# A change to a kernel

A Trainium2 kernel in raw Bass. Each change is traced through the code before it is run; then its result is given, and at the end why.

## The inputs

From the reference program:

~~~python
D_MODEL = 1024
BATCH = 1
SEQ = 256
DEPTH = 2
DEC_BATCH = 8
DEC_SEQ = 8
PAST_LEN = 1024
PAGE_SIZE = 128
N_A_LAYERS = DEPTH // 2
N_B_LAYERS = DEPTH - N_A_LAYERS
CONV_WIDTH = 31
CONV_STATE = CONV_WIDTH - 1
N_HEADS = 8
QK_NOPE = 128
QK_ROPE = 64
V_HEAD = 128
KV_LORA = 256
Q_LORA = 512
ROPE_BASE = 10000.0
Q_BLOCK = 128
SCORE_SCALE = (QK_NOPE + QK_ROPE) ** -0.5
N_EXPERTS = 16
N_GROUPS = 4
EXPERTS_PER_GROUP = N_EXPERTS // N_GROUPS
TOP_K = 2
D_EXPERT = 512
ALPHA = (2 * DEPTH) ** 0.25
BETA = (8 * DEPTH) ** -0.25
LN_EPS = 1e-5
RMS_EPS = 1e-6
kernel_name = 'yoco_conformer_mla_groupmoe_step'
_drawn_inputs = setup_inputs
def setup_inputs(seed: int = 0) -> dict:
    key = jax.random.key(seed)
    ks = jax.random.split(key, 40)
    counter = iter(range(40))
    def nrm(shape, scale):
        return jax.random.normal(ks[next(counter)], shape, jnp.float32) * scale
    n_pages = PAST_LEN // PAGE_SIZE
    n_used = DEC_BATCH * n_pages
    n_pool = (n_used * 5) // 4
    d, f, e = D_MODEL, D_EXPERT, N_EXPERTS
    return {
        'x_prompt': nrm((BATCH, SEQ, d), 1.0),
        'x_sample': nrm((DEC_BATCH, DEC_SEQ, d), 1.0),
        'state_conv': nrm((N_A_LAYERS, DEC_BATCH, CONV_STATE, d), 0.5),
        'cache_ckv': nrm((n_pool, PAGE_SIZE, KV_LORA), 1.0),
        'cache_kpe': nrm((n_pool, PAGE_SIZE, QK_ROPE), 1.0),
        'page_table': jax.random.permutation(ks[next(counter)], n_pool)[:n_used].reshape(DEC_BATCH, n_pages).astype(jnp.int32),
        'a_w_pw1': nrm((N_A_LAYERS, d, 2 * d), d ** -0.5),
        'a_b_pw1': nrm((N_A_LAYERS, 2 * d), 0.02),
        'a_w_dw': nrm((N_A_LAYERS, CONV_WIDTH, d), CONV_WIDTH ** -0.5),
        'a_b_dw': nrm((N_A_LAYERS, d), 0.02),
        'a_g_cn': 1.0 + nrm((N_A_LAYERS, d), 0.02),
        'a_b_cn': nrm((N_A_LAYERS, d), 0.02),
        'a_w_pw2': nrm((N_A_LAYERS, d, d), BETA * d ** -0.5),
        'a_b_pw2': nrm((N_A_LAYERS, d), 0.02),
        'ln_mix_g': 1.0 + nrm((DEPTH, d), 0.02),
        'ln_mix_b': nrm((DEPTH, d), 0.02),
        'ln_ffn_g': 1.0 + nrm((DEPTH, d), 0.02),
        'ln_ffn_b': nrm((DEPTH, d), 0.02),
        'b_w_dq': nrm((N_B_LAYERS, d, Q_LORA), d ** -0.5),
        'b_g_q': 1.0 + nrm((N_B_LAYERS, Q_LORA), 0.02),
        'b_w_uq': nrm((N_B_LAYERS, Q_LORA, N_HEADS, QK_NOPE + QK_ROPE), Q_LORA ** -0.5),
        'b_w_o': nrm((N_B_LAYERS, N_HEADS * V_HEAD, d), BETA * (N_HEADS * V_HEAD) ** -0.5),
        's_w_dkv': nrm((d, KV_LORA), d ** -0.5),
        's_g_kv': 1.0 + nrm((KV_LORA,), 0.02),
        's_w_kr': nrm((d, QK_ROPE), d ** -0.5),
        's_w_uk': nrm((KV_LORA, N_HEADS, QK_NOPE), KV_LORA ** -0.5),
        's_w_uv': nrm((KV_LORA, N_HEADS, V_HEAD), BETA * KV_LORA ** -0.5),
        'r_w': nrm((d, e), d ** -0.5),
        'r_b': nrm((e,), 0.01),
        'e_w1': nrm((DEPTH, e, d, f), d ** -0.5),
        'e_w3': nrm((DEPTH, e, d, f), d ** -0.5),
        'e_w2': nrm((DEPTH, e, f, d), BETA * f ** -0.5),
    }
def setup_inputs(seed=0):
    import zlib
    import numpy as np
    out = dict(_drawn_inputs(seed))
    spreads = {}
    factors = {'cache_ckv': 4.538,
     'cache_kpe': 2.935,
     'a_g_cn': 2.797,
     'a_b_cn': 8.0,
     'b_g_q': 8.0,
     's_g_kv': 2.723}
    for name, (base, spread) in spreads.items():
        noise = np.random.default_rng([zlib.crc32(name.encode()), seed]).standard_normal(out[name].shape)
        drawn = base * np.exp(spread * noise) if base else spread * noise
        out[name] = jnp.asarray(drawn.astype(out[name].dtype))
    for name, factor in factors.items():
        out[name] = (out[name] * factor).astype(out[name].dtype)
    return out
~~~

## The kernel

This version passes the check below. Parts that the changes do not touch are left out, as marked.

~~~python
from contextlib import ExitStack
import numpy as np
import concourse.bass as bass
from concourse import mybir
F32 = mybir.dt.float32
I32 = mybir.dt.int32
ALU = mybir.AluOpType
ACT = mybir.ActivationFunctionType
AX = mybir.AxisListType
P = 128
D = 1024
KD = D // P
SEQ, DB, DS = 256, 8, 8
NS = DB * DS
T = SEQ + NS
TILES = [(0, 128), (128, 128), (256, 64)]
# ... lines 17 to 20 left out
NH, NOPE, ROPE, VH = 8, 128, 64, 128
KV, QR = 256, 512
# ... lines 23 to 25 left out
NPOOL = 80
SCALE = float((NOPE + ROPE) ** -0.5)
E, NG, EG, FE = 16, 4, 4, 512
DEPTH = 2
# ... lines 30 to 36 stand in the diff
R_WIDE = R_IOTA + T + 4
def tables():
    i = np.arange(P)
    ident = np.eye(P, dtype=np.float32)
    before = (i[:, None] < i[None, :]).astype(np.float32)
# ... lines 42 to 49 left out
    for n, (t0, m) in enumerate(TILES):
# ... lines 51 to 66 left out
    route = np.zeros((P, R_WIDE), np.float32)
    route[:, R_ORDER:R_ORDER + 3 * NG] = NG - np.arange(3 * NG) % NG
    route[:, R_IOTA:R_WIDE] = np.arange(T + 4)
    route[:, R_EXP:R_EXP + E] = np.arange(E)
    for n, (t0, m) in enumerate(TILES):
        route[:, R_TOK + n] = t0 + i - T
    route[:, R_TRASH] = T + i % C
    return dict(c_ident=ident, c_before=before, c_rope_T=rope_T, c_rope_tok=rope_tok, c_swap=swap,
                c_causal=causal, c_own=own, c_route=route)
def trunk_step(nc, a):
    VECS = [("a_b_pw1", 16), ("a_b_dw", 8), ("a_g_cn", 8), ("a_b_cn", 8), ("b_g_q", 4)]
    NVEC = sum(n for _, n in VECS)
    MISC = 9 * 16
# ... lines 80 to 86 stand in the diff
    ctx = ExitStack()
    with ctx:
        def sb(name, shape, dt=F32):
            return ctx.enter_context(nc.sbuf_tensor(name, shape, dt))
        def sem(name):
            return ctx.enter_context(nc.semaphore(name))
        def part(buf, at, *dims):
            n = int(np.prod(dims))
            v = buf[:, at:at + n]
            if len(dims) == 2:
                v = v.rearrange("p (a b) -> p a b", a=dims[0])
            elif len(dims) == 3:
                v = v.rearrange("p (a b c) -> p a b c", a=dims[0], b=dims[1])
            elif len(dims) == 4:
                v = v.rearrange("p (a b c d) -> p a b c d", a=dims[0], b=dims[1], c=dims[2])
            return v
        x_rows = [nc.dram_tensor(f"x_rows{l}", [ROWS, D], F32).ap() for l in range(DEPTH)]
        u_rows = [nc.dram_tensor(f"u_rows{s}", [P, WC + 4], F32).ap() for s in range(2)]
        w13 = [sb(f"w13_{s}", [P, 2 * KD * FE]) for s in range(2)]
        w2 = [sb(f"w2_{s}", [P, 4 * D]) for s in range(2)]
        dbuf = sb("dbuf", [P, 16384])
        x_tok = sb("x_tok", [P, 3, D])
        xT_buf = sb("xT", [P, KD * T])
        xT = part(xT_buf, 0, KD, T)
        ln_gb = sb("ln_gb", [P, 2 * D])
        ln_g, ln_b = part(ln_gb, 0, D), part(ln_gb, D, D)
        ident = sb("ident", [P, P])
        ones = sb("ones", [P, P])
        before = sb("before", [P, P])
        eps = sb("eps", [P, 1])
        spare2 = sb("spare2", [1, 16])
        spare = sb("spare", [1, 5])
        vec_T = sb("vec_T", [P, 48])
        dw_T = sb("dw_T", [P, KD, CW])
        rw = sb("rw", [P, KD, E])
        rb = sb("rb", [P, 3, E])
        route = sb("route", [P, R_WIDE])
# ... lines 124 to 130 stand in the diff
        ukT_buf = sb("ukT", [P, NH * KV])
        ukT = part(ukT_buf, 0, NH, KV)
        B = [ctx.enter_context(nc.psum_tensor(f"bank{i}", [P, 512], F32))[:, :] for i in range(2)]
        wide = ctx.enter_context(nc.psum_tensor("wide", [P, 1024], F32))
        B += [wide[:, 0:512], wide[:, 512:1024]]
        wide2 = ctx.enter_context(nc.psum_tensor("wide2", [P, 1024], F32))
        B += [wide2[:, 0:512], wide2[:, 512:1024]]
        B += [ctx.enter_context(nc.psum_tensor(f"bank{i}", [P, 512], F32))[:, :] for i in range(6, 8)]
        TURN, UP, DOWN = B[0], B[1], B[6]
        TOTAL = [[wide[:, 0:512], wide[:, 512:1024]], [wide2[:, 0:512], wide2[:, 512:1024]],
                 [B[7][0:C], B[7][C:2 * C]]]
        TOTAL_ROWS = [[wide[:, :]], [wide2[:, :]], TOTAL[2]]
        pw1 = [part(dbuf, s * 2048, KD, 2, P) for s in range(2)]
        pw2 = part(dbuf, 4096, KD, D)
        b_out = part(dbuf, 12288, D)
        dw_rows = part(dbuf, 13312, D)
# ... lines 147 to 152 left out
        state = part(w13[1], KD * EXT, 2, D)
        u_last = part(w2[1], 0, 2, D)
# ... lines 155 to 159 left out
        pT = sb("pT", [P, 384])
        zeros = pT[:, 0:SEQ]
        tap_w = [part(ukT_buf, s * 1024, GROUPS, STEPS, 32) for s in range(2)]
        tap_col = part(dbuf, 13904, KD, GROUPS, STEPS)
        pick32 = sb("pick32", [P, 32])
        terms = part(ln_gb, 0, NS, CW)
        W13 = [[[part(w, (n * KD + k) * FE, FE) for k in range(KD)] for n in range(2)] for w in w13]
        W2 = [[part(w, k * D, D) for k in range(4)] for w in w2]
        third_w1, third_w3a = part(dbuf, 0, KD, FE), part(dbuf, 4096, 5, FE)
        third_w3b, third_w2b = part(xT_buf, 0, 3, FE), part(xT_buf, 3 * FE, 1, D)
        third_w2a = x_tok[:]
        W13 += [[[third_w1[:, k] for k in range(KD)],
                 [third_w3a[:, k] if k < 5 else third_w3b[:, k - 5] for k in range(KD)]]]
# ... lines 173 to 191 stand in the diff
        aff, sel, masked = rt
        pair_sum = part(dbuf, R0 + 144, 3 * NG, 6)
        small = [part(dbuf, R0 + 216 + 12 * n, 12) for n in range(6)]
        top8 = part(dbuf, R0 + 288, 3, 8)
        oh = part(dbuf, R0 + 312, 2, 3, E)
        picked = part(dbuf, R0 + 408, 2, 3, E)
        mask = part(dbuf, R0 + 504, 3, E)
# ... lines 199 to 209 stand in the diff
        wuq = part(dbuf, 6656, 4, NH * (NOPE + ROPE))
        wuk = part(dbuf, 12800, 2, NH * NOPE)
        r1 = w13[1]
        q_peT = part(r1, 0, 4, T)
# ... lines 214 to 230 left out
        causal = sb("causal", [P, 384])
        sm = sb("sm", [P, 2, 8])
# ... lines 233 to 272 left out
        r_logit, r_aff, r_product, r_onehot, idx_ready, cnt_set = (
            sem(n) for n in ("r_logit", "r_aff", "r_product", "r_onehot", "idx_ready", "cnt_set"))
# ... lines 275 to 286 left out
        m_idx, m_xg, m_hot, m_hotc, m_turned, m_copied, m_up, m_act, m_hid, m_ht, m_htc, m_down, m_y = (
            sem("more_" + n) for n in ("idx", "xg", "hot", "hotc", "turned", "copied", "up", "act", "hid", "ht", "htc", "down",
# ... lines 289 to 318 left out
        def sp_program(sp):
            sp.dma_start(ident[:], a["c_ident"]).then_inc(ld_ident, 16)
# ... lines 321 to 324 left out
            def load_pw1(j, s):
                for h in range(2):
                    sp.dma_start(pw1[s][:, :, h], w1v[:, :, h, bass.ts(j, P)]).then_inc(pw1_ready[s], 16)
# ... lines 328 to 353 left out
            def load_13(l, e, s):
                for n in range(2):
                    sp.dma_start(part(w13[s], n * KD * FE, KD, FE), w13_rows(l, n, e)).then_inc(w13_ready[s], 16)
            def load_2(l, e, s):
                sp.dma_start(part(w2[s], 0, 4, D), w2_rows(l, e)).then_inc(w2_ready[s], 16)
            def third_dbuf(l, n):
                rows = w13_rows(l, n, 2)
                sp.dma_start(third_w3a if n else third_w1, rows[:, 0:5] if n else rows).then_inc(w13_ready[2], 16)
# ... lines 362 to 369 left out
            def load_over(l, e, s, old):
                served = sp.value_load(rounds[0:1, 2, bass.ds(old, 1)], min_val=1, max_val=ROUNDS_MAX + 1)
                sp.wait_ge(up_done, old + (E * l + 1))
                sp.wait_ge(m_up, served)
                load_13(l, e, s)
                sp.wait_ge(down_done, old + (E * l + 1))
                sp.wait_ge(m_down, served)
# ... lines 377 to 406 left out
        def pool_program(pool):
            nc.gpsimd.memset(eps[:], LN_EPS)
            nc.gpsimd.memset(rms_eps[:], RMS_EPS).then_inc(m_down, 1)
            nc.gpsimd.memset(spare[:], 0.0).then_inc(m_up, 1)
            nc.gpsimd.memset(spare2[:], 0.0).then_inc(m_turned, 1)
# ... lines 412 to 415 left out
            for i in range(3):
                pool.dma_start(rb[:, i], a["r_b"].unsqueeze(0).broadcast_to([P, E])).then_inc(ld_misc, 16)
            pool.dma_start(b_out, a["a_b_pw2"].broadcast_to([P, D])).then_inc(ld_misc, 16)
            pool.dma_start(before[:], a["c_before"]).then_inc(ld_misc, 16)
            pool.dma_start(route[:], a["c_route"]).then_inc(ld_misc, 16)
# ... lines 421 to 423 left out
            for rows in x_rows:
                pool.dma_start(rows[T:ROWS].rearrange("r (h c) -> r h c", h=4),
                               zeros[0:C].unsqueeze(1).to_broadcast([C, 4, SEQ])).then_inc(trash_set, 16)
# ... lines 427 to 429 left out
            for n, (t0, m) in enumerate(TILES):
                nc.gpsimd.tensor_scalar(x_tok[0:m, n], x_tok[0:m, n], ALPHA, None, ALU.mult).then_inc(x_scaled, 1)
            for n, (t0, m) in enumerate(TILES):
                pool.wait_ge(x_scaled, n + 1)
                nc.gpsimd.tensor_tensor(x_tok[0:m, n], x_tok[0:m, n], b_out[0:m], ALU.add).then_inc(x_scaled, 1)
# ... lines 435 to 440 left out
            for p in range(DB // 2):
                with pool.Fori(0, 2 * NPG // 4) as it:
                    page = [pool.value_load(pages[0:1, bass.ds(it * 4 + p * 2 * NPG + n, 1)], min_val=0,
                                            max_val=NPOOL - 1) for n in range(4)]
                    for n in range(4):
                        src = a["cache_kpe"][bass.ds(page[n], 1)].rearrange("o p r -> p (o r)")
                        if n == 0 and p >= 2:
                            pool.wait_ge(kt_turned, 12 * (p - 1))
                        elif n == 0:
                            pool.wait_ge(put_done, E // 2 * PUTS)
                        pool.dma_start(cpe[p % 2][:, bass.ds(it * 4 + n, 1)].rearrange("p o r -> p (o r)"), src)\
                            .then_inc(cpe_ready[p % 2], 16)
            pool_experts(pool, 1)
        def pool_experts(pool, l):
            pool.wait_ge(idx_ready, l + 1)
            pool.wait_ge(x_stored, 48 * (l + 1))
            pool.wait_ge(trash_set, 16 * DEPTH)
            g0 = E * l
            def gather(e, s, g):
                nc.gpsimd.tensor_copy(idx_col[s][:], idx[:, bass.ds(e, 1)]).then_inc(idx_set, 1)
                pool.wait_ge(idx_set, g + 1)
                step(1)
                nc.gpsimd.indirect_dma_start(xg[s], None, x_rows[l],
# ... lines 464 to 479 stand in the diff
            gather(0, 0, g0)
            gather(1, 1, g0 + 1)
            pool.wait_ge(cnt_set, l + 1)
# ... lines 483 to 490 left out
        def act_program(act):
            for j, (name, n) in enumerate(VECS):
                r0 = sum(c for _, c in VECS[:j])
                act.dma_start(vec_rows[r0:r0 + n], a[name][0].rearrange("(r c) -> r c", c=P)).then_inc(ld_vec, 16)
# ... lines 495 to 559 left out
        def load_norm(act, n):
# ... lines 561 to 563 left out
            act.dma_start(ln_g, a[g][n // 2:n // 2 + 1].broadcast_to([P, D])).then_inc(ln_ready, 16)
            act.dma_start(ln_b, a[b][n // 2:n // 2 + 1].broadcast_to([P, D])).then_inc(ln_ready, 16)
        def copy_xT(act, r):
            for n in range(6):
                i, q = divmod(n, 2)
                t0, m = TILES[i]
                act.wait_ge(xT_turned, 6 * r + n + 1)
                src = B[n % 2][:, 0:4 * m].rearrange("p (k t) -> p k t", k=4)
                nc.scalar.activation(xT[:, 4 * q:4 * q + 4, t0:t0 + m], src, ACT.Copy).then_inc(xT_copied, 1)
        def act_experts(act, l):
# ... lines 574 to 576 left out
            for i, (t0, m) in enumerate(TILES):
                act.wait_ge(ln_done, 6 * l + i + 1)
                act.dma_start(x_rows[l][t0:t0 + m], x_tok[0:m, i]).then_inc(x_stored, 16)
                for q in range(2):
                    act.wait_ge(xT_turned, 6 * r + 2 * i + q + 1)
                    src = B[q][:, 0:4 * m].rearrange("p (k t) -> p k t", k=4)
                    nc.scalar.activation(xT[:, 4 * q:4 * q + 4, t0:t0 + m], src, ACT.Copy).then_inc(xT_copied, 1)
# ... lines 584 to 588 left out
            for i, (t0, m) in enumerate(TILES):
# ... lines 590 to 593 left out
            def xe_copy(g, s):
                act.wait_ge(xe_turned, g + 1)
                nc.scalar.activation(xe[s], TURN[:, :].rearrange("p (k t) -> p k t", k=KD), ACT.Copy)\
                    .then_inc(xe_copied, 1)
            def silu(g):
                act.wait_ge(up_done, g + 1)
                nc.scalar.activation(act_b, UP[0:C], ACT.Silu).then_inc(act_done, 1)
            def copy_hot(n):
                act.wait_ge(hot_turned, n + 1)
# ... lines 603 to 619 stand in the diff
            with act.Fori(0, (E - 2) // 2) as it:
                for s in range(2):
                    e = it * 2 + s
                    silu(e + g0)
# ... lines 624 to 635 left out
        def pe_program(pe):
# ... lines 637 to 641 left out
            nc.tensor.transpose(B[2][:, 0:NVEC], vec_rows[0:NVEC], ident[0:NVEC, 0:NVEC])
            for k in range(KD):
                last = nc.tensor.transpose(B[2][:, 64 + k * CW:64 + (k + 1) * CW], dw_rows[0:CW, k * P:(k + 1) * P],
                                           ident[0:CW, 0:CW])
            last.then_inc(par_turned, 1)
            pe.wait_ge(ld_state, 32)
            for h in range(2):
                for q in range(2):
                    for k in range(4):
                        last = nc.tensor.transpose(B[4 + 2 * h + q][:, k * 4 * CS:(k + 1) * 4 * CS],
                                                   state[0:4 * CS, h, (4 * q + k) * P:(4 * q + k + 1) * P],
                                                   ident[0:4 * CS, 0:4 * CS])
# ... lines 654 to 748 left out
        def pe_experts(pe, l, left, w_out, ready):
# ... lines 750 to 779 left out
            pe.wait_ge(r_onehot, 3 * l + MASK)
            rank = DOWN[:, 0:3 * E]
# ... lines 782 to 785 left out
            for n, (t0, m) in enumerate(TILES):
                last = nc.tensor.matmul(UP[:, 0:E], ones[0:m, :], mask[0:m, n], start=(n == 0), stop=(n == 2))
            last.then_inc(r_product, 1)
            pe.wait_ge(r_onehot, 3 * l + HOT)
            def to_slots(dst, left, right_of):
                for n in range(6):
                    m = TILES[n % 3][1]
                    last = nc.tensor.matmul(dst, left[0:m, n], right_of(n, m), start=(n == 0), stop=(n == 5))
                return last
            to_slots(TURN[0:C, 0:E], hot, lambda n, m: right[0:m, n]).then_inc(r_product, 1)
            for i, (t0, m) in enumerate(TILES):
                for h in range(2):
                    last = nc.tensor.matmul(TOTAL[i][h], resid[0:m, 0:m], x_tok[0:m, i, h * 512:(h + 1) * 512], start=True,
                                            stop=False)
                last.then_inc(x_alpha, 1)
            g0 = E * l
            def turn_rows(bank, src, n, r0=0):
                for k in range(n):
# ... lines 804 to 809 stand in the diff
            def up(x, bank, w):
                for k in range(KD):
                    for n in range(2):
                        last = nc.tensor.matmul(bank[n * C:(n + 1) * C], x[:, k], w[n][k], start=(k == 0),
                                                stop=(k == KD - 1))
                return last
            def down(h, bank, w):
                for k in range(4):
                    for n in range(2):
                        last = nc.tensor.matmul(bank[n * C:(n + 1) * C], h[:, k], w[k][:, n * 512:(n + 1) * 512],
                                                start=(k == 0), stop=(k == 3))
                return last
            def do_up(g, s, w, n13):
                pe.wait_ge(w13_ready[w], n13)
                pe.wait_ge(xe_copied, g + 1)
                up(xe[s], UP, W13[w]).then_inc(up_done, 1)
            def do_hidden(g):
                pe.wait_ge(hid_done, g + 1)
                turn_rows(UP, hid, 4).then_inc(ht_turned, 1)
            def do_down(g, s, w, n2, n_hot):
# ... lines 830 to 835 left out
                down(hT[s], DOWN, W2[w]).then_inc(down_done, 1)
            def turn_hot(n):
                pe.wait_ge(y_copied, n * 2 + 1)
                pe.wait_ge(hot_set, n + 1)
                for i, (t0, m) in enumerate(TILES):
                    last = nc.tensor.transpose(DOWN[:, t0:t0 + m], hot_pair[0:m, i].rearrange("p s c -> p (s c)"),
                                               ident[0:m, 0:m])
                last.then_inc(hot_turned, 1)
            def put(w, left, rows, stop=False):
                i, h = PUT_ORDER[w]
                t0, m = TILES[i]
                for h in range(2) if i == 2 else (h,):
                    last = nc.tensor.matmul(TOTAL[i][h], left[:, t0:t0 + m], rows[:, h * 512:(h + 1) * 512], start=False,
                                            stop=stop)
                return last
            def put_rows(n, puts=range(PUTS), stop=False):
                if 0 in puts:
                    pe.wait_ge(y_copied, n * 2 + 2)
                    pe.wait_ge(hot_copied, n + 1)
# ... lines 855 to 881 stand in the diff
            n1, n0 = 16 * 8 * l, 16 * 7 * l
            p0 = E // 2 * l
            def expert(e, s, w, n13, n2, n_next, pair):
                first = isinstance(e, int) and e == 0
# ... lines 886 to 893 left out
                    put_rows(pair + (p0 - 1), range(0, 2))
                do_hidden(e + g0)
                if s == 0 and not first:
                    put_rows(pair + (p0 - 1), range(2, PUTS))
# ... lines 898 to 904 stand in the diff
            expert(1, 1, 1, 2 * n0 + 32, n0 + 16, n + 32, 0)
            expert(2, 0, 2, 48 * (l + 1), 32 * (l + 1), n + 32, 1)
            with pe.Fori(0, (E - 4) // 2) as it:
                expert(it * 2 + 3, 1, 0, it * 32 + (2 * n1 + 64), it * 16 + (n1 + 32), it * 16 + (n + 48), it + 1)
# ... lines 909 to 911 left out
        def dve_program(dve):
            V = nc.vector
            seq = [0]
            def after(ins):
                seq[0] += 1
                ins.then_inc(dve_seq, 1)
                dve.wait_ge(dve_seq, seq[0])
            def mark(ins):
                seq[0] += 1
                ins.then_inc(dve_seq, 1)
                return seq[0]
# ... lines 923 to 927 left out
            zeroed = mark(V.memset(tap_col, 0.0))
            mark(V.tensor_reduce(pick32[:], ident[:].rearrange("p (r m) -> p m r", r=4), AX.X, ALU.add))
            dve.wait_ge(glu_done, 1)
            dve.wait_ge(dve_seq, zeroed)
            for g in range(GROUPS):
                for d in range(SHIFTS):
                    n = STEPS if d < 3 else STEPS - 1
                    last = mark(V.tensor_copy(tap_col[32 * d:32 * d + 32, :, g, 0:n],
                                              dw_T[32 * g:32 * g + 32, :, d:CW:SHIFTS]))
            dve.wait_ge(dve_seq, last)
            def set_taps(j):
                if j >= 2:
                    dve.wait_ge(conv_done, j - 1)
                V.tensor_tensor(tap_w[j % 2].rearrange("p g q m -> p (g q) m"),
                                pick32[:].unsqueeze(1).to_broadcast([P, GROUPS * STEPS, 32]),
                                tap_col[:, j].rearrange("p g q -> p (g q)").unsqueeze(2)
                                .to_broadcast([P, GROUPS * STEPS, 32]), ALU.mult).then_inc(tap_w_set, 1)
# ... lines 945 to 953 left out
            def glu(j):
                s = j % 2
                dve.wait_ge(sig_done, j + 1)
                V.scalar_tensor_tensor(ext[:, j, CS:EXTP], B[2 * s][:, 0:SEQ], vec_T[:, j:j + 1], sig[s][:, 0:SEQ],
                                       ALU.add, ALU.mult).then_inc(glu_p, 1)
                V.scalar_tensor_tensor(ext_s[:, j, :, CS:EXTS],
                                       B[2 * s][:, SEQ:T].rearrange("p (b s) -> p b s", b=DB), vec_T[:, j:j + 1],
                                       sig[s][:, SEQ:T].rearrange("p (b s) -> p b s", b=DB),
                                       ALU.add, ALU.mult).then_inc(glu_done, 1)
            def samples(j):
# ... lines 964 to 968 left out
                V.tensor_reduce(acc[:, j, SEQ:T], terms, AX.X, ALU.add).then_inc(term_set, 1)
            def first_block():
                dve.wait_ge(conv_done, 1)
                V.tensor_scalar(acc[:, 0, 0:SEQ], B[6][:, 0:SEQ], vec_T[:, 16:17], None, ALU.add).then_inc(first_done, 1)
# ... lines 973 to 1006 left out
            V.scalar_tensor_tensor(rstd_c, B[5][:, 0:T], 1.0 / D, rstd_c, ALU.mult, ALU.subtract).then_inc(var_set, 1)
# ... lines 1008 to 1017 left out
            def norm(n, i, m, rows=None):
                V_x = x_tok[0:m, i]
                dve.wait_ge(ln_ready, 32 * (n + 1))
                rows = [V_x] if rows is None else rows
# ... lines 1022 to 1029 left out
                V.scalar_tensor_tensor(V_x, V_x, rstd[0:m, i], ln_b[0:m], ALU.mult, ALU.add).then_inc(ln_done, 1)
# ... lines 1031 to 1056 left out
        def dve_experts(dve, l, after, mark, seq, stats, norm):
# ... lines 1058 to 1062 left out
            after(V.tensor_tensor(sel, aff, rb[:], ALU.add))
            s4 = sel.rearrange("p i (g b) -> p (i g) b", g=NG)
            mark(V.tensor_tensor(pair_sum[:, :, 0:2], s4[:, :, 0:2], s4[:, :, 2:4], ALU.add))
            mark(V.tensor_tensor(pair_sum[:, :, 2:4], s4[:, :, 0:4:2], s4[:, :, 1:4:2], ALU.add))
            mark(V.tensor_tensor(pair_sum[:, :, 4:5], s4[:, :, 0:1], s4[:, :, 3:4], ALU.add))
            after(V.tensor_tensor(pair_sum[:, :, 5:6], s4[:, :, 1:2], s4[:, :, 2:3], ALU.add))
# ... lines 1069 to 1072 left out
            after(V.tensor_tensor(by_tile[1], by_tile[0], best[:, 0:3].unsqueeze(2).to_broadcast([P, 3, NG]),
                                  ALU.is_equal))
            after(V.tensor_tensor(ranked, ranked, route[:, R_ORDER:R_ORDER + 3 * NG], ALU.mult))
            after(V.tensor_reduce(best[:, 3:6], by_tile[1], AX.X, ALU.max))
            after(V.tensor_tensor(by_tile[2], by_tile[1], best[:, 3:6].unsqueeze(2).to_broadcast([P, 3, NG]),
                                  ALU.is_equal))
            after(V.tensor_scalar(pen, one, BIG, -BIG, ALU.mult, ALU.add))
            after(V.tensor_tensor(masked.rearrange("p i (g b) -> p (i g) b", g=NG), s4,
                                  pen.unsqueeze(2).to_broadcast([P, 3 * NG, EG]), ALU.add))
            for i in range(3):
                last = mark(V.max(top8[:, i], masked[:, i]))
            dve.wait_ge(dve_seq, last)
            for i in range(3):
                last = mark(V.max_index(top_at[:, i], top8[:, i], masked[:, i]))
            dve.wait_ge(dve_seq, last)
            after(V.tensor_tensor(oh, route[:, R_EXP:R_EXP + E].unsqueeze(1).unsqueeze(1).to_broadcast([P, 2, 3, E]),
                                  top_at[:, :, 0:2].rearrange("p i k -> p k i").unsqueeze(3)
                                  .to_broadcast([P, 2, 3, E]), ALU.is_equal))
            V.tensor_tensor(mask, oh[:, 0], oh[:, 1], ALU.add).then_inc(r_onehot, 1)
            oh6 = oh.rearrange("p k i e -> p (k i) e")
            picked6 = picked.rearrange("p k i e -> p (k i) e")
            rank6, value6, own_slot = own_gate[:, 6:12], best[:, 6:12], own_gate[:, 0:6]
            def by_token(v):
# ... lines 1096 to 1101 stand in the diff
            after(V.tensor_reduce(rank6, picked6, AX.X, ALU.add))
            mark(V.tensor_tensor(hot, slots, rank6.unsqueeze(2).to_broadcast([P, 6, C]), ALU.is_equal))
            after(V.tensor_tensor(by_token(value6), token, by_token(rank6), ALU.subtract))
# ... lines 1105 to 1133 stand in the diff
                mark(V.tensor_copy(dst[:, 0:step], src[:, 0:step]))
                after(V.tensor_tensor(dst[:, step:E], src[:, step:E], src[:, 0:E - step], ALU.add))
                src, dst = dst, src
            after(V.tensor_tensor(dst, src, n16, ALU.subtract))
            if l == 0:
                after(V.memset(total_rounds[:], 0.0))
            mark(V.tensor_copy(rounds[0:1, 0], n16[0:1]))
            mark(V.tensor_scalar(rounds[0:1, 2], src[0:1], total_rounds[0:1], 1.0, ALU.add, ALU.add))
            after(V.tensor_scalar(dst, dst, total_rounds[:], None, ALU.add))
            mark(V.tensor_copy(rounds[0:1, 1], dst[0:1]))
            last = mark(V.tensor_tensor(total_rounds[:], total_rounds[:], src[:, E - 1:E], ALU.add))
            dve.wait_ge(dve_seq, last)
            g0, p0 = E * l, E // 2 * l
            def build(out, first, e):
                for i in range(3):
# ... lines 1149 to 1154 stand in the diff
                for s in range(2):
                    last = build(hot_pair[:, :, s], slice(R_IOTA + 1, R_IOTA + 1 + C), e + s)
# ... lines 1157 to 1163 stand in the diff
                dve.wait_ge(act_done, g + 1)
                V.tensor_tensor(hid, act_b, UP[C:2 * C], ALU.mult).then_inc(hid_done, 1)
            def copy_hidden(g, s):
                dve.wait_ge(ht_turned, g + 1)
                V.tensor_copy(hT[s], UP[:, 0:4 * C].rearrange("p (k t) -> p k t", k=4)).then_inc(ht_copied, 1)
            def copy_y(g, s):
                dve.wait_ge(down_done, g + 1)
                for h in range(2):
# ... lines 1172 to 1191 stand in the diff
                for s in range(2):
                    gate_hidden(e + (g0 + s))
                    copy_hidden(e + (g0 + s), s)
                    copy_y(e + (g0 + s), s)
# ... lines 1196 to 1201 left out
            for i, (t0, m) in enumerate(TILES):
                dve.wait_ge(put_done, n * PUTS + (2, 4, 5)[i])
                stats(2 * l + 1, i, m, TOTAL[i])
                norm(2 * l + 1, i, m, TOTAL_ROWS[i])
        def sp_attention(sp, load_13, load_2, third_dbuf, third_rest, load_rest):
            def load_pair(p):
                with sp.Fori(0, 2 * NPG // 4) as it:
                    page = [sp.value_load(pages[0:1, bass.ds(it * 4 + p * 2 * NPG + n, 1)], min_val=0,
                                          max_val=NPOOL - 1) for n in range(4)]
                    for n in range(4):
                        src = a["cache_ckv"][bass.ds(page[n], 1)].rearrange("o p r -> p (o r)")
                        if n == 0 and p >= 2:
                            sp.wait_ge(cache_ready[p % 2], 32 * NPG)
                        elif n == 0:
                            sp.wait_ge(put_done, E // 2 * PUTS)
                        sp.dma_start(cache[p][:, bass.ds(it * 4 + n, 1)].rearrange("p o r -> p (o r)"), src)\
                            .then_inc(cache_ready[p % 2], 16)
            sp.wait_ge(ld_misc, MISC)
            sp.wait_ge(put_done, E // 2 * PUTS)
            sp.dma_start(gkv, a["s_g_kv"].unsqueeze(0).broadcast_to([P, KV])).then_inc(ld_att, 16)
# ... lines 1222 to 1248 left out
        def act_attention(act):
# ... lines 1250 to 1272 left out
            for h in range(NH):
                act.wait_ge(q_done, h + 1)
                nc.scalar.activation(qT[:, h], B[h % 2][:, 0:T], ACT.Copy).then_inc(qT_copied, 1)
            for g in range(4):
                act.wait_ge(uk_turned, g + 1)
                nc.scalar.activation(ukT[:, 2 * g:2 * g + 2], B[7 if g % 2 == 0 else 2].rearrange("p (h r) -> p h r", h=2),
                                     ACT.Copy).then_inc(uk_copied, 1)
            for h in range(NH + 1):
# ... lines 1281 to 1288 left out
                if h >= 1:
# ... lines 1290 to 1292 left out
                    nc.scalar.activation(pT[:], B[5][:, 0:384], ACT.Copy).then_inc(p_copied, 1)
# ... lines 1294 to 1303 left out
            def copy_keys(p):
                for n in range(0, 12, 2):
                    act.wait_ge(kt_turned, 12 * p + n + 1)
                    dst, rows = kt_place(n)
                    nc.scalar.activation(dst, key_bank(n)[0:rows, :], ACT.Copy).then_inc(kt_a, 1)
# ... lines 1309 to 1321 left out
            for h in range(NH):
                act.wait_ge(uv_done, h + 1)
                nc.scalar.activation(oT[:, h], B[5 if h % 2 == 0 else 7][:, 0:T], ACT.Copy).then_inc(oT_copied, 1)
# ... lines 1325 to 1332 left out
        def pe_attention(pe):
# ... lines 1334 to 1406 left out
            for h in range(NH + 1):
# ... lines 1408 to 1422 left out
                if h < NH:
# ... lines 1424 to 1427 left out
                    r0 = (h % 2) * ROPE
# ... lines 1429 to 1467 left out
            def score(p):
# ... lines 1469 to 1472 left out
                for half in range(3):
                    if half == 2 and p:
                        pe.wait_ge(ols_ready, p)
                    for c in range(3):
                        for b in range(2):
                            rows = slice(0, P if c < 2 else ROPE)
# ... lines 1479 to 1494 left out
            for p in range(DB // 2):
# ... lines 1496 to 1508 left out
                nc.tensor.transpose(B[7][0:NS, 0:P], probs_new, ident[:]).then_inc(sp_turned, 1)
# ... lines 1510 to 1530 left out
        def dve_attention(dve, after, mark, seq):
# ... lines 1532 to 1549 left out
            V.tensor_scalar(rq, B[2][:, 0:T], 1.0 / QR, RMS_EPS, ALU.mult, ALU.add).then_inc(cq_var, 1)
# ... lines 1551 to 1558 left out
            def rotate(p):
# ... lines 1560 to 1562 left out
                ins = V.tensor_tensor(q_peT[:, p], q_peT[:, p], q_tmp, ALU.add)
# ... lines 1564 to 1573 left out
            for h in range(NH + 1):
                s = h % 2
                if h < NH:
# ... lines 1577 to 1579 left out
                    V.tensor_tensor(sc[s], B[4 if s == 0 else 7][:, 0:384], causal[:], ALU.add).then_inc(s_read, 1)
# ... lines 1581 to 1604 left out
            def copy_keys(p):
                for n in range(1, 12, 2):
                    dve.wait_ge(kt_turned, 12 * p + n + 1)
                    dst, rows = kt_place(n)
                    V.tensor_copy(dst, key_bank(n)[0:rows, :]).then_inc(kt_d, 1)
# ... lines 1610 to 1667 left out
~~~

## The check

Each version is built for the chip and then run in the instruction-level simulator with its race detector on. The run must end, and the outputs must be finite and agree with the reference within bounds. A version can fail by a data race, a semaphore race, a deadlock, NaN or inf, wrong values, a read of memory that it has not written, or a refusal by the build. The simulator fills memory that was never written with NaN and refuses most reads of bytes that still belong to an earlier tile.

## Change 1, to the kernel above

~~~diff
--- before.py
+++ after.py
@@ -30,7 +30,8 @@
 ALPHA = float((2 * DEPTH) ** 0.25)
 LN_EPS, RMS_EPS = 1e-5, 1e-6
 C = 64
-CHUNKS = T // C
+H = C // 2
+MORE = (T - C) // H
 BIG = 1e30
 ROWS = T + C
 R_ORDER, R_EXP, R_TOK, R_TRASH, R_IOTA = 0, 12, 28, 31, 32
@@ -80,7 +81,7 @@
     SHIFTS, GROUPS, STEPS = 4, 4, 8
     WC = SEQ + 4 * STEPS - 4
     UB = [7, 4, 5, 7]
-    ROUNDS_MAX = DEPTH * 2 * T // C
+    ROUNDS_MAX = DEPTH * 2 * T // H
     OUT_STORES = 10
     PUT_ORDER = [(0, 0), (0, 1), (1, 0), (1, 1), (2, 0)]
     PUTS = len(PUT_ORDER)
@@ -124,7 +125,8 @@
         bn = sb("bn", [P, 3, 2, 6])
         mv = sb("mv", [P, 3, 2])
         rstd = sb("rstd", [P, 3, 1])
-        idx = sb("idx", [C, CHUNKS * E], I32)
+        idx = sb("idx", [C, E], I32)
+        idx_more = sb("idx_more", [H, MORE * E], I32)
         idx_col = [sb(f"idx_col{s}", [C, 1], I32) for s in range(3)]
         rounds = sb("rounds", [1, 3, E], I32)
         total_rounds = sb("total_rounds", [P, 1])
@@ -173,19 +175,20 @@
         W2 += [[third_w2a[:, k] if k < 3 else third_w2b[:, 0] for k in range(4)]]
         M0 = 6656
         xg = [part(dbuf, M0, D)[s * C:(s + 1) * C] for s in range(2)]
-        xg_more, y_more = (part(dbuf, M0 + 1024, D)[s * C:(s + 1) * C] for s in range(2))
-        act_b, act_more = (part(dbuf, M0 + 2048, FE)[s * C:(s + 1) * C] for s in range(2))
-        hid, hid_more = (part(dbuf, M0 + 2560, FE)[s * C:(s + 1) * C] for s in range(2))
+        xg_more = part(dbuf, M0 + 1024, D)[0:H]
+        y_more = part(dbuf, M0 + 6912, D // 4)
+        act_b, hid = part(dbuf, M0 + 2048, FE)[0:C], part(dbuf, M0 + 2560, FE)[0:C]
+        act_more, hid_more = (part(dbuf, M0 + at, FE // 2)[C:2 * C] for at in (2048, 2560))
         xe = [part(dbuf, M0 + 3072 + s * 512, KD, C) for s in range(2)]
-        xe_more = part(dbuf, M0 + 4096, KD, C)
+        xe_more = part(dbuf, M0 + 4096, KD, H)
         hT = [part(dbuf, M0 + 4608 + s * 256, 4, C) for s in range(2)]
-        hT_more = part(dbuf, M0 + 5120, 4, C)
+        hT_more = part(dbuf, M0 + 5120, 2, 2, H)
         y_pair = part(dbuf, M0 + 5376, D)
-        hot_more = part(dbuf, M0 + 6400, 3, C)
-        resid = part(dbuf, M0 + 6656, P)
+        hot_more = part(dbuf, M0 + 6400, 3, 4, H)
+        resid = part(dbuf, M0 + 6784, P)
         hot_pair = part(ukT_buf, 0, 3, 2, C)
         put_pair = part(ukT_buf, 384, T)
-        put_more = part(ukT_buf, 704, T)[C:2 * C]
+        put_more = part(ukT_buf, 704, T)
         rank1, gates = part(ukT_buf, 1024, 3, E), part(ukT_buf, 1072, 3, E)
         R0 = M0 + 1024
         rt = [part(dbuf, R0 + 48 * n, 3, E) for n in range(3)]
@@ -199,11 +202,11 @@
         right = part(dbuf, R0 + 552, 6, E)
         cnt, n16, c16, d16 = (part(dbuf, R0 + 648 + 16 * n, E) for n in range(4))
         chunk6, rest6, slot6 = (part(dbuf, R0 + 712 + 6 * n, 6) for n in range(3))
-        of_chunk = part(dbuf, R0 + 730, 6, CHUNKS - 1)
+        of_chunk = part(dbuf, R0 + 1344, 6, MORE)
         gate_sum = part(dbuf, R0 + 754, 3)
         hot = part(dbuf, R0 + 768, 6, C)
-        hot_rest = part(dbuf, R0 + 1152, 6, C)
-        right_rest = part(dbuf, R0 + 1536, 6, CHUNKS - 1, E)
+        hot_rest = part(dbuf, R0 + 1152, 6, H)
+        right_rest = part(dbuf, R0 + 1536, 6, MORE, E)
         top_at = sb("top_at", [P, 3, 8], mybir.dt.uint32)
         wdq = part(dbuf, 0, KD, QR)
         wkv = part(dbuf, 4096, KD, KV + ROPE)
@@ -464,16 +467,16 @@
                                              bass.IndirectOffsetOnAxis(ap=idx_col[s][:], axis=0))\
                     .then_inc(xg_ready[s], 16)
             def further(e):
-                count = pool.value_load(rounds[0:1, 0, bass.ds(e, 1)], min_val=0, max_val=CHUNKS - 1)
+                count = pool.value_load(rounds[0:1, 0, bass.ds(e, 1)], min_val=0, max_val=MORE)
                 first = pool.value_load(rounds[0:1, 1, bass.ds(e, 1)], min_val=0, max_val=ROUNDS_MAX)
                 with pool.If(count > 0):
                     with pool.Fori(1, count + 1) as c:
                         pool.wait_ge(m_turned, first + c)
-                        nc.gpsimd.tensor_copy(idx_col[2][:], idx[:, bass.ds(c * E + e, 1)]).then_inc(m_idx, 1)
+                        nc.gpsimd.tensor_copy(idx_col[2][0:H], idx_more[:, bass.ds(c * E + (e - E), 1)]).then_inc(m_idx, 1)
                         pool.wait_ge(m_idx, first + c)
                         step(3)
                         nc.gpsimd.indirect_dma_start(xg_more, None, x_rows[l],
-                                                     bass.IndirectOffsetOnAxis(ap=idx_col[2][:], axis=0))\
+                                                     bass.IndirectOffsetOnAxis(ap=idx_col[2][0:H], axis=0))\
                             .then_inc(m_xg, 16)
                 with pool.Else():
                     pass
@@ -603,17 +606,17 @@
                 nc.scalar.activation(put_pair, DOWN[:, 0:T], ACT.Copy).then_inc(hot_copied, 1)
             def further(e):
                 act.wait_ge(cnt_set, l + 1)
-                count = act.value_load(rounds[0:1, 0, bass.ds(e, 1)], min_val=0, max_val=CHUNKS - 1)
+                count = act.value_load(rounds[0:1, 0, bass.ds(e, 1)], min_val=0, max_val=MORE)
                 first = act.value_load(rounds[0:1, 1, bass.ds(e, 1)], min_val=0, max_val=ROUNDS_MAX)
                 with act.If(count > 0):
                     with act.Fori(1, count + 1) as c:
                         act.wait_ge(m_turned, first + c + 1)
-                        nc.scalar.activation(xe_more, TURN[:, :].rearrange("p (k t) -> p k t", k=KD), ACT.Copy)\
+                        nc.scalar.activation(xe_more, TURN[:, 0:KD * H].rearrange("p (k t) -> p k t", k=KD), ACT.Copy)\
                             .then_inc(m_copied, 1)
                         act.wait_ge(m_up, first + c + 1)
-                        nc.scalar.activation(act_more, UP[0:C], ACT.Silu).then_inc(m_act, 1)
+                        nc.scalar.activation(act_more, UP[0:C, 0:FE // 2], ACT.Silu).then_inc(m_act, 1)
                         act.wait_ge(m_hot, first + c)
-                        nc.scalar.activation(put_more, TURN[0:C, 0:T], ACT.Copy).then_inc(m_hotc, 1)
+                        nc.scalar.activation(put_more, TURN[:, 0:T], ACT.Copy).then_inc(m_hotc, 1)
                 with act.Else():
                     pass
             xe_copy(g0, 0)
@@ -804,6 +807,35 @@
                     last = nc.tensor.matmul(bank[:, k * C:(k + 1) * C], src[:, k * P:(k + 1) * P],
                                             ident[r0:r0 + C, r0:r0 + C], start=True, stop=True, is_transpose=k > 0)
                 return last
+            def turn_more():
+                for k in range(KD):
+                    last = nc.tensor.matmul(TURN[:, k * H:(k + 1) * H], xg_more[:, k * P:(k + 1) * P], ident[0:H, 0:H],
+                                            start=True, stop=True, is_transpose=k > 0)
+                return last
+            def up_more(w):
+                for k in range(KD):
+                    for q in range(4):
+                        n, lo = q // 2, q % 2 * (FE // 2)
+                        last = nc.tensor.matmul(UP[q * H:(q + 1) * H, 0:FE // 2], xe_more[:, k],
+                                                w[n][k][:, lo:lo + FE // 2], start=(k == 0), stop=(k == KD - 1))
+                return last
+            def turn_hidden_more():
+                for c in range(2):
+                    last = nc.tensor.matmul(UP[:, c * C:(c + 1) * C], hid_more[:, c * P:(c + 1) * P],
+                                            ident[C:2 * C, C:2 * C], start=True, stop=True, is_transpose=c > 0)
+                return last
+            def down_more(w):
+                for k in range(4):
+                    for q in range(4):
+                        last = nc.tensor.matmul(DOWN[q * H:(q + 1) * H, 0:D // 4], hT_more[:, k % 2, k // 2],
+                                                w[k][:, q * (D // 4):(q + 1) * (D // 4)], start=(k == 0), stop=(k == 3))
+                return last
+            def put_rows_more():
+                for i, (t0, m) in enumerate(TILES):
+                    for q in (0, 2, 1, 3):
+                        rows, lo = slice(q * H, (q + 1) * H), q % 2 * (D // 4)
+                        nc.tensor.matmul(TOTAL[i][q // 2][:, lo:lo + D // 4], put_more[rows, t0:t0 + m], y_more[rows],
+                                         start=False, stop=False)
             def turn(g, s, n):
                 pe.wait_ge(xg_ready[s], n)
                 turn_rows(TURN, xg[s], KD, s * C).then_inc(xe_turned, 1)
@@ -855,27 +887,27 @@
                 for w in puts:
                     put(w, put_pair, y_pair, stop).then_inc(put_done, 1)
             def further(e, w):
-                count = pe.value_load(rounds[0:1, 0, bass.ds(e, 1)], min_val=0, max_val=CHUNKS - 1)
+                count = pe.value_load(rounds[0:1, 0, bass.ds(e, 1)], min_val=0, max_val=MORE)
                 first = pe.value_load(rounds[0:1, 1, bass.ds(e, 1)], min_val=0, max_val=ROUNDS_MAX)
                 with pe.If(count > 0):
                     with pe.Fori(1, count + 1) as c:
                         pe.wait_ge(xe_copied, g0 + E if isinstance(e, int) and e == E - 1 else e + (g0 + 2))
                         pe.wait_ge(y_copied, e + (g0 + 1))
                         pe.wait_ge(m_xg, (first + c) * 16)
-                        turn_rows(TURN, xg_more, KD).then_inc(m_turned, 1)
+                        turn_more().then_inc(m_turned, 1)
                         pe.wait_ge(m_copied, first + c)
-                        up(xe_more, UP, W13[w]).then_inc(m_up, 1)
+                        up_more(W13[w]).then_inc(m_up, 1)
                         pe.wait_ge(m_hid, first + c)
-                        turn_rows(UP, hid_more, 4, C).then_inc(m_ht, 1)
+                        turn_hidden_more().then_inc(m_ht, 1)
                         for i, (t0, m) in enumerate(TILES):
-                            last = nc.tensor.transpose(TURN[0:C, t0:t0 + m], hot_more[0:m, i], ident[0:m, 0:m])
+                            last = nc.tensor.transpose(TURN[:, t0:t0 + m], hot_more[0:m, i].rearrange("p q c -> p (q c)"),
+                                                       ident[0:m, 0:m])
                         last.then_inc(m_hot, 1)
                         pe.wait_ge(m_htc, first + c)
-                        down(hT_more, DOWN, W2[w]).then_inc(m_down, 1)
+                        down_more(W2[w]).then_inc(m_down, 1)
                         pe.wait_ge(m_y, first + c)
                         pe.wait_ge(m_hotc, first + c)
-                        for p in range(PUTS):
-                            put(p, put_more, y_more)
+                        put_rows_more()
                 with pe.Else():
                     pass
             n = 16 * (E // 2) * l
@@ -898,7 +930,7 @@
                 do_down(e + g0, s, w, n2, None if s == 0 else pair + (p0 + 1))
                 further(e, w)
             pe.wait_ge(r_onehot, 3 * l + HOT_REST)
-            to_slots(DOWN[0:C, 0:E * (CHUNKS - 1)], hot_rest,
+            to_slots(DOWN[0:H, 0:E * MORE], hot_rest,
                      lambda n, m: right_rest[0:m, n].rearrange("p q e -> p (q e)")).then_inc(r_product, 1)
             turn(g0, 0, n + 16)
             expert(0, 0, 0, 2 * n1 + 32, n1 + 16, n + 16, 0)
@@ -1096,6 +1128,7 @@
                 return v.rearrange("p (k i) -> p k i", k=2)
             token = route[:, R_TOK:R_TOK + 3].unsqueeze(1).to_broadcast([P, 2, 3])
             slots = route[:, R_IOTA:R_IOTA + C].unsqueeze(1).to_broadcast([P, 6, C])
+            slots_more = route[:, R_IOTA:R_IOTA + H].unsqueeze(1).to_broadcast([P, 6, H])
             dve.wait_ge(r_product, 4 * l + RANK)
             rank = DOWN[:, 0:3 * E].rearrange("p (i e) -> p i e", i=3)
             after(V.tensor_tensor(picked, oh, rank.unsqueeze(1).to_broadcast([P, 2, 3, E]), ALU.mult))
@@ -1105,29 +1138,29 @@
             V.tensor_tensor(right, oh6, value6.unsqueeze(2).to_broadcast([P, 6, E]), ALU.mult)\
                 .then_inc(r_onehot, 1)
             mark(V.scalar_tensor_tensor(rank1, rank, 1.0, mask, ALU.add, ALU.mult))
-            after(V.tensor_scalar(chunk6, rank6, float(C), None, ALU.is_ge))
+            after(V.tensor_scalar(chunk6, rank6, float(C), 1.0, ALU.is_ge, ALU.add))
             after(V.tensor_tensor(gates, mask, aff, ALU.mult))
             dve.wait_ge(r_product, 4 * l + SLOT)
             V.tensor_scalar(idx[:, 0:E], TURN[0:C, 0:E], route[0:C, R_TRASH:R_TRASH + 1], None, ALU.add)\
                 .then_inc(idx_ready, 1)
             mark(V.tensor_copy(cnt, UP[:, 0:E]))
             mark(V.tensor_reduce(gate_sum, gates, AX.X, ALU.add))
-            for q in range(2, CHUNKS):
-                after(V.scalar_tensor_tensor(chunk6, rank6, float(q * C), chunk6, ALU.is_ge, ALU.add))
+            for q in range(1, MORE):
+                after(V.scalar_tensor_tensor(chunk6, rank6, float(C + q * H), chunk6, ALU.is_ge, ALU.add))
             mark(V.reciprocal(gate_sum, gate_sum))
-            after(V.scalar_tensor_tensor(rest6, chunk6, -float(C), rank6, ALU.mult, ALU.add))
-            mark(V.tensor_tensor(hot_rest, slots, rest6.unsqueeze(2).to_broadcast([P, 6, C]), ALU.is_equal))
+            after(V.scalar_tensor_tensor(rest6, chunk6, -float(H), rank6, ALU.mult, ALU.add))
+            mark(V.tensor_tensor(hot_rest, slots_more, rest6.unsqueeze(2).to_broadcast([P, 6, H]), ALU.is_equal))
             mark(V.tensor_tensor(gates, gates, gate_sum.unsqueeze(2).to_broadcast([P, 3, E]), ALU.mult))
             mark(V.tensor_tensor(by_token(slot6), token, by_token(rest6), ALU.subtract))
             after(V.tensor_tensor(of_chunk,
-                                  route[:, R_IOTA + 1:R_IOTA + CHUNKS].unsqueeze(1).to_broadcast([P, 6, CHUNKS - 1]),
-                                  chunk6.unsqueeze(2).to_broadcast([P, 6, CHUNKS - 1]), ALU.is_equal))
-            after(V.tensor_tensor(of_chunk, of_chunk, slot6.unsqueeze(2).to_broadcast([P, 6, CHUNKS - 1]), ALU.mult))
-            V.tensor_tensor(right_rest, oh6.unsqueeze(2).to_broadcast([P, 6, CHUNKS - 1, E]),
-                            of_chunk.unsqueeze(3).to_broadcast([P, 6, CHUNKS - 1, E]), ALU.mult).then_inc(r_onehot, 1)
+                                  route[:, R_IOTA + 2:R_IOTA + 2 + MORE].unsqueeze(1).to_broadcast([P, 6, MORE]),
+                                  chunk6.unsqueeze(2).to_broadcast([P, 6, MORE]), ALU.is_equal))
+            after(V.tensor_tensor(of_chunk, of_chunk, slot6.unsqueeze(2).to_broadcast([P, 6, MORE]), ALU.mult))
+            V.tensor_tensor(right_rest, oh6.unsqueeze(2).to_broadcast([P, 6, MORE, E]),
+                            of_chunk.unsqueeze(3).to_broadcast([P, 6, MORE, E]), ALU.mult).then_inc(r_onehot, 1)
             after(V.tensor_scalar(n16, cnt, float(C), None, ALU.is_gt))
-            for c in range(2, CHUNKS):
-                after(V.scalar_tensor_tensor(n16, cnt, float(c * C), n16, ALU.is_gt, ALU.add))
+            for c in range(1, MORE):
+                after(V.scalar_tensor_tensor(n16, cnt, float(C + c * H), n16, ALU.is_gt, ALU.add))
             after(V.tensor_copy(c16, n16))
             src, dst = c16, d16
             for step in (1, 2, 4, 8):
@@ -1149,6 +1182,11 @@
                     last = V.tensor_scalar(out[:, i], route[:, first], rank1[:, i, bass.ds(e, 1)],
                                            gates[:, i, bass.ds(e, 1)], ALU.is_equal, ALU.mult)
                 return last
+            def build_more(c, e):
+                for i in range(3):
+                    V.tensor_scalar(hot_more[:, i],
+                                    route[:, bass.ds(c * H + (R_IOTA + 1 + H), H)].unsqueeze(1).to_broadcast([P, 4, H]),
+                                    rank1[:, i, bass.ds(e, 1)], gates[:, i, bass.ds(e, 1)], ALU.is_equal, ALU.mult)
             def build_pair(e, n):
                 if not (isinstance(n, int) and n == 0):
                     dve.wait_ge(hot_turned, n)
@@ -1157,7 +1195,7 @@
                 last.then_inc(hot_set, 1)
             build_pair(0, p0)
             dve.wait_ge(r_product, 4 * l + REST)
-            V.tensor_scalar(idx[:, E:], DOWN[0:C, 0:E * (CHUNKS - 1)], route[0:C, R_TRASH:R_TRASH + 1], None,
+            V.tensor_scalar(idx_more[:, :], DOWN[0:H, 0:E * MORE], route[0:H, R_TRASH:R_TRASH + 1], None,
                             ALU.add).then_inc(cnt_set, 1)
             dve.wait_ge(cnt_set, l + 1)
             def gate_hidden(g):
@@ -1172,20 +1210,17 @@
                     last = V.tensor_copy(y_pair[s * C:(s + 1) * C, h * 512:(h + 1) * 512], DOWN[h * C:(h + 1) * C, :])
                 last.then_inc(y_copied, 1)
             def further(e):
-                count = dve.value_load(rounds[0:1, 0, bass.ds(e, 1)], min_val=0, max_val=CHUNKS - 1)
+                count = dve.value_load(rounds[0:1, 0, bass.ds(e, 1)], min_val=0, max_val=MORE)
                 first = dve.value_load(rounds[0:1, 1, bass.ds(e, 1)], min_val=0, max_val=ROUNDS_MAX)
                 with dve.If(count > 0):
                     with dve.Fori(1, count + 1) as c:
-                        build(hot_more, bass.ds(c * C + (R_IOTA + 1), C), e)
+                        build_more(c, e)
                         dve.wait_ge(m_act, first + c)
-                        V.tensor_tensor(hid_more, act_more, UP[C:2 * C], ALU.mult).then_inc(m_hid, 1)
+                        V.tensor_tensor(hid_more, act_more, UP[C:2 * C, 0:FE // 2], ALU.mult).then_inc(m_hid, 1)
                         dve.wait_ge(m_ht, first + c)
-                        V.tensor_copy(hT_more, UP[:, 0:4 * C].rearrange("p (k t) -> p k t", k=4))\
-                            .then_inc(m_htc, 1)
+                        V.tensor_copy(hT_more.rearrange("p c h t -> p (c h t)"), UP[:, 0:2 * C]).then_inc(m_htc, 1)
                         dve.wait_ge(m_down, first + c + 1)
-                        for h in range(2):
-                            last = V.tensor_copy(y_more[:, h * 512:(h + 1) * 512], DOWN[h * C:(h + 1) * C, :])
-                        last.then_inc(m_y, 1)
+                        V.tensor_copy(y_more, DOWN[:, 0:D // 4]).then_inc(m_y, 1)
                 with dve.Else():
                     pass
             def pair(e):
~~~

### Trace

1. Hunks in order.
 - Constants: `H` = 32, `MORE` = (320-64)/32 = 8, and `ROUNDS_MAX` = 40.
 - SBUF: `idx` shrinks to [64,16], and `idx_more` [32,128] I32 is new.
 - dbuf views: `xg_more`, `y_more`, `act_more`, `hid_more`, `xe_more`, `hT_more`, `hot_more` and `resid` move or change shape. `put_more` gets all partitions.
 - Routing scratch: `of_chunk`, `hot_rest` and `right_rest` change.
 - Pool `further`: 32-row gather through `idx_more`.
 - ACT `further`: narrower TURN and UP reads, full-height `put_more`.
 - PE: five new helpers on TURN, UP, DOWN and TOTAL, and a changed `to_slots`.
 - DVE: chunk arithmetic, `build_more`, `idx_more`, and single copies in `further`.

2. Chunk arithmetic. `chunk6` starts as (rank>=64)+1, and the loop `range(1, MORE)` adds thresholds 96..288.
 - Rank 0..63 gives chunk 1, 64..95 gives 2, 160 gives 5, and 319 gives 9.
 - `rest6` = rank-32*chunk: 64 gives 0, 95 gives 31, 160 gives 0, 319 gives 31.
 - Can ranks 32..63, whose rest is 0..31, leak into a slot? `of_chunk` compares with `R_IOTA + 2`.., the values 2..9, so chunk 1 matches nothing and its `right_rest` rows are zero.
 - A filled slot i sums to t-320-i, and adding `R_TRASH` = 320+i gives t. An empty one gives trash row 320+i, below ROWS = 384.
 - `n16` is 0 at cnt 64, 1 at 65 and 96, 2 at 97, and 8 at 320, equal to MORE. The counts agree.

3. Index bounds.
 - Pool reads `c * E + (e - E)`: c=1, e=0 gives 0; c=8, e=15 gives 127, the last column of 128.
 - `build_more` starts at c*32+65. At c=1 it is column 97, values 65..96, which is `rank1` for ranks 64..95. At c=8 it covers 321..352, inside R_WIDE = 356.

4. dbuf layout, relative to M0 = 6656.
 - `hot_more` is 6400..6784, `resid` 6784..6912, `y_more` 6912..7168. `y_pair` ends at 6400.
 - `hot_rest` is R0+1152..1344 and `of_chunk` 1344..1392, so they touch but do not overlap.
 - `right_rest` grew to 768 columns: R0+1536..2304, or M0+2560..3328. `xe[0]` begins at M0+3072. Can ACT overwrite `right_rest` while PE still reads it?
 - PE issues `to_slots(DOWN[0:H, 0:E * MORE], ...)` and then `turn(g0, 0, n + 16)`, whose last matmul increments `xe_turned`. ACT waits `xe_turned` at `g+1` before writing `xe[s]`. The Trainium skill (TensorE) states that matmuls start and end in program order, so that wait covers the earlier reads. The new overlap is ordered.
 - The overlap with `hid` is also ordered: DVE passes the `REST` wait before any `gate_hidden`.
 - Aliases in left-out lines around dbuf 13568..13824 cannot be judged. The visible ones, `dw_rows` and `wuk`, are inputs to earlier phases.

5. SBUF space. `idx` goes from 320 to 64 bytes per partition and `idx_more` adds 512, so growth is 256 bytes.
 - Visible large buffers after the change: 65536+32768+65536+12288+10240+8192+8192 = 202752. Adding ident/ones/before 1536, route 1424, dw_T 992, rw/rb/vec_T 896, pT and causal 3072, and pick32 128 gives 210800.
 - Small visible tensors: bn, mv and rstd 180; idx and idx_more 576; idx_col 12; rounds and total_rounds 196; top_at 96; sm 64; eps and spares 88. That is 1212, so 212012 of about 212992.
 - Left-out allocations decide the rest. Space is a real risk that cannot be closed.

6. One further round, by value.
 - `turn_more` fills TURN columns 0..255, and ACT copies exactly 8*32 of them into `xe_more`.
 - `up_more` writes `UP[q * H:(q + 1) * H, 0:FE // 2]`. q 0,1 are the w1 halves and q 2,3 the w3 halves. With M=32 each `start` at k=0 clears only its own quadrant of the bank, so four open groups coexist.
 - ACT takes partitions 0..63 into `act_more` at 64..127. DVE multiplies by UP[64:128]. Row 64+32*half+t then holds f = half*256+column.
 - `turn_hidden_more` gives column c*64+half*32+t for f = half*256+c*128+p. Down block k needs half = k//2 and c = k%2, exactly `hT_more[:, k % 2, k // 2]`.
 - `down_more` leaves output quarter q on partitions 32q..32q+31. `put_rows_more` sends it to half q//2 at column 256*(q%2). The four copies in `hot_more` give `put_more` one selector per quarter. Values are right.

7. Synchronisation in that round.
 - `build_more` carries no increment. It precedes the `m_hid` instruction on the in-order DVE queue, and PE transposes `hot_more` after `m_hid`. The next `build_more` follows the DVE wait on `m_down`, which PE raises after those transposes.
 - UP is reused by `turn_hidden_more` after `m_hid` and by the next `up_more` after `m_htc`. DOWN is protected by `m_y`.
 - TURN is overwritten by the hot transposes after `m_copied`, and the ACT read is closed by `m_hotc` before `put_rows_more`.
 - `y_more` is rewritten only after the next `m_down`, behind the puts on PE. Increment counts per round are unchanged: one each, 16 for `m_xg`.
 - `idx_more` is written with `cnt_set`, which Pool waits for before `further`.

8. `put_rows_more` and row tiles. K=32 at rows 0, 64, 32, 96 is issued in the order `(0, 2, 1, 3)`.
 - q=0 and q=1 write one bank from different row tiles with only q=2 between. The Trainium skill (PSUM) says different row tiles may not access one bank at the same time and that software must see to it; queue order alone does not settle this on silicon.
 - The interleave separates direct neighbours: banks A, B, A, B for i=0 and 1; for i=2, partitions 0..63 and 64..127 of bank 7 in turn. No semaphore separates q=0 from q=1, so a hazard remains. The columns are disjoint, and every access is from one engine in program order.
 - Whether the detector flags two PE writes in queue order is not shown.

9. Operand legality and initialised reads.
 - Output starts 0/32/64/96 with M=32, and row starts at the same values with K=32, are the tile positions the Trainium skill (TensorE) allows. No Pool or DMA operand is in PSUM.
 - `put_more` and `y_more` are written on all 128 partitions before any read, and `xg_more` on all 32 that are read. `TOTAL` bits are set over the full columns by the `resid` matmuls with `start=True`, so `start=False` accumulates.

10. Weighing. No certain fault emerges. The riskiest new overlap, `right_rest` under `xe[0]`, closes on `act.wait_ge(xe_turned, g + 1)`. The open risks are, first, a build refusal on 256 more bytes near the limit, then a bank conflict reported among the row tiles of `put_rows_more`. The forecast is a pass, with moderate confidence.

Verdict before the run: it passes the check (chance of passing: 62 in 100).

### Result

The version failed with a data race.

~~~text
PsumBankConflict: PSUM bank conflict (core 0): PE WRITE(wide) and the earlier PE WRITE(wide) both use PSUM bank 2, partitions 0-31, and nothing orders them: the earlier instruction is PE instruction #893 and engine PE is only synchronized with PE instructions through #892. PSUM collision: two Tensor Engine matmuls from different row tiles (stationary operands at SBUF partitions 0 and 32, tiling mode 32x128) write the same PSUM bank quadrant (partitions 0-127 and 0-127) without ordering. The PE array runs different row tiles of one tiling mode concurrently; on trn2 this is NRT error 1004 (PSUM_COLLISION) at 4 or more fp32 columns per matmul and silently wrong sums at 1-2 columns.
Prior Instruction I-4285 :  PE Matmult wait:S[more_hotc]>=R[PE_tmp_4214] out=[dt.float32@wide_set:[[1024, 128], [1, 256]]] in=[dt.float32@dbuf_set+13568:[[16384, 32], [1, 256]], dt.float32@ukT_set+704:[[2048, 32], [1, 128]]] start_tensor_calc=False stop_tensor_calc=False tile_size=(32, 128) tile_position=(0, 0) 
Current Instruction I-4287 :  PE Matmult out=[dt.float32@wide_set+256:[[1024, 128], [1, 256]]] in=[dt.float32@dbuf_set+537856:[[16384, 32], [1, 256]], dt.float32@ukT_set+66240:[[2048, 32], [1, 128]]] start_tensor_calc=False stop_tensor_calc=False tile_size=(32, 128) tile_position=(32, 0) 
~~~

## Trying a fix

Step 8 found it: PE #893 is `put_rows_more` with i=0, q=0 (row tile 0, `wide` column 0), I-4287 is q=1 (row tile 32, column 256), both bank 2. A completion wait must part q=0,2 from q=1,3, for every tile.

~~~diff
--- before.py
+++ after.py
@@ -274,4 +274,5 @@
         dve_seq = sem("dve_seq")
         var_ready, rstd_ready, ln_done, x_stored = (sem(n) for n in ("var_ready", "rstd_ready", "ln_done", "x_stored"))
+        m_half_put = sem("more_half_put")
         r_logit, r_aff, r_product, r_onehot, idx_ready, cnt_set = (
             sem(n) for n in ("r_logit", "r_aff", "r_product", "r_onehot", "idx_ready", "cnt_set"))
@@ -831,10 +832,15 @@
                                                 w[k][:, q * (D // 4):(q + 1) * (D // 4)], start=(k == 0), stop=(k == 3))
                 return last
-            def put_rows_more():
-                for i, (t0, m) in enumerate(TILES):
-                    for q in (0, 2, 1, 3):
-                        rows, lo = slice(q * H, (q + 1) * H), q % 2 * (D // 4)
-                        nc.tensor.matmul(TOTAL[i][q // 2][:, lo:lo + D // 4], put_more[rows, t0:t0 + m], y_more[rows],
-                                         start=False, stop=False)
+            def put_rows_more(n):
+                for odd in range(2):
+                    if odd:
+                        pe.wait_ge(m_half_put, n)
+                    for i, (t0, m) in enumerate(TILES):
+                        for q in (odd, odd + 2):
+                            rows, lo = slice(q * H, (q + 1) * H), odd * (D // 4)
+                            last = nc.tensor.matmul(TOTAL[i][q // 2][:, lo:lo + D // 4], put_more[rows, t0:t0 + m],
+                                                    y_more[rows], start=False, stop=False)
+                    if not odd:
+                        last.then_inc(m_half_put, 1)
             def turn(g, s, n):
                 pe.wait_ge(xg_ready[s], n)
@@ -908,5 +914,5 @@
                         pe.wait_ge(m_y, first + c)
                         pe.wait_ge(m_hotc, first + c)
-                        put_rows_more()
+                        put_rows_more(first + c)
                 with pe.Else():
                     pass
~~~

Each group now gives a bank quadrant one row tile, and the last even matmul's increment, waited for at `first + c`, orders the groups; PE completes in order. One increment per round matches that count from zero. In bank 7, q=0 and q=2 use different quadrants. Between rounds, existing waits intervene. New risks are one more semaphore, and a fault the first stop hid, perhaps in later reuse of these banks. A pass is more likely than not. Chance of passing: 80 in 100.

The patched version passed the check.

The pass confirms that `m_half_put` orders the colliding puts for all three tiles; the patched version was not run on a chip. It cures the fault and keeps the 32-row rounds. It orders more than the rule asks: every odd put waits for all six even ones, although only q=0 and q=1, and q=2 and q=3, of the same tile share a bank quadrant. The cause's "must part" is too strong: one row tile per bank would also do.

## Why change 1 failed

The Trainium skill (PSUM) gives the deciding rule: two TensorE writes from different row tiles of one tiling mode into one bank × quadrant collide unless software orders them. Before the change, `put_more` and `y_more` both sat on partitions 64..127, so all further puts had one row tile. With 256 columns per matmul, a chip would by the skill raise error 1004.

The trace in hindsight. Step 8 had the exact pair and cited the rule, then weakened it with disjoint columns and "from one engine in program order". Neither helps: the Trainium skill (TensorE) says that matmuls on different row groups run concurrently, and a collision needs only the same bank × quadrant.

Step 10 then ranked a build refusal above this and forecast a pass. The run reached the simulator, so the space risk of step 5 did not come about.

Step 4 calls `wuk` an input to an earlier phase. That holds only for the layer 1 experts, since the attention that uses `wuk` comes after the layer 0 experts. The failure does not turn on it.

For i=2 step 8 separates only the two halves of bank 7. Within partitions 0..63, q=0 and q=1 also collide, and q=2 and q=3 likewise in 64..127. The patched version orders those pairs too. It leaves q=0 and q=2 in different quadrants of bank 7 with no wait between them, which the simulator accepts. The skill quotes AWS's rule for row tiles per bank, and the error it reports as measured for them was in one bank × quadrant, so the pass does not settle that pair on a chip.

To carry over. When a change makes matmuls with a contraction of 64 rows or fewer read their operands at different start partitions, list for each PSUM bank × quadrant which row tiles write it. Two different ones of one tiling mode can collide unless a wait that covers the completion of the earlier write, or an explicit drain, stands between them, whatever the columns and whatever matmul of that mode is issued between.
